# A change to a kernel

A Trainium2 kernel in raw Bass. Each change is traced through the code before it is run; then its result is given, and at the end why.

## The inputs

From the reference program:

~~~python
D_MODEL = 1024
BATCH = 1
SEQ = 512
DEPTH = 2
HEAD_DIM = 64
N_HEADS = D_MODEL // HEAD_DIM
N_MIXERS = 4
GROUP_HEADS = N_HEADS // N_MIXERS
GROUP_WIDTH = GROUP_HEADS * HEAD_DIM
D_FF = 4 * D_MODEL
NORM_EPS = 1e-6
Q_BLOCK = 128
NEG_INF = -1e30
FORCE = 1e30
TINY = 1e-30
N_BUCKETS = 32
MAX_DISTANCE = 128
N_BIAS_HEADS = 3 * GROUP_HEADS
MOBA_BLOCK = 256
MOBA_TOPK = 3
MOBA_Q_CHUNK = 64
NSA_KV_DIM = HEAD_DIM
CMP_LEN = 32
CMP_STRIDE = 16
CMP_HIDDEN = 256
SLC_LEN = 64
SLC_TOPN = 4
WINDOW = 512
DIFF_HALF = HEAD_DIM // 2
SPLIT_SIZES = ((GROUP_WIDTH,) * 3
               + (GROUP_WIDTH,) * 3
               + (GROUP_WIDTH,)
               + (NSA_KV_DIM,) * 6
               + (3 * GROUP_HEADS,)
               + (GROUP_WIDTH,) * 3)
D_IN = sum(SPLIT_SIZES)
D_FF_2 = 2816
D_POOL = 256
POOL_WINDOWS = (2, 4, 8, 16)
POOL_GROUP = D_POOL // len(POOL_WINDOWS)
D_CONV = 256
CONV_WIDTH = 3
NA_HEADS = 8
NA_HEAD_DIM = 64
D_NA = NA_HEADS * NA_HEAD_DIM
def setup_inputs(seed=0):
    out = dict(first_inputs(seed))
    for name, value in second_inputs(seed + 1).items():
        if name != "x":
            out[name + "_2"] = value
    return out
def setup_inputs(seed=0):
    import zlib
    import numpy as np
    out = dict(_drawn_inputs(seed))
    spreads = {}
    factors = {'cmp_pos_k': 23.094,
     'cmp_pos_v': 3.044,
     'diff_lambda': 15.2,
     'pool_scale_2': 3.249,
     'rpb_2': 64.0}
    for name, (base, spread) in spreads.items():
        noise = np.random.default_rng([zlib.crc32(name.encode()), seed]).standard_normal(out[name].shape)
        drawn = base * np.exp(spread * noise) if base else spread * noise
        out[name] = jnp.asarray(drawn.astype(out[name].dtype))
    for name, factor in factors.items():
        out[name] = (out[name] * factor).astype(out[name].dtype)
    return out
~~~

## The kernel

This version passes the check below. Parts that the changes do not touch are left out, as marked.

~~~python
import math
from collections import namedtuple
from contextlib import ExitStack
import numpy as np
import concourse.bass as bass
from concourse import mybir
ALU = mybir.AluOpType
ACT = mybir.ActivationFunctionType
AX = mybir.AxisListType
F32 = mybir.dt.float32
F32R = mybir.dt.float32r
P = 128
# ... lines 13 to 20 left out
PAIRS = HEADS // 2
# ... lines 22 to 51 left out
PART = 8
# ... lines 53 to 108 left out
Unit = namedtuple("Unit", "kind stage pair t part")
UNITS = [Unit("nsa", pair, pair, t, branch) for pair in range(PAIRS) for branch in range(2) for t in range(NT)]
UNITS += [Unit("stick", 2 + pair, pair, t, 0) for pair in range(PAIRS) for t in range(NT)]
UNITS += [Unit("diff", 4 + pair, pair, t, hh) for pair in range(PAIRS) for t in range(NT) for hh in range(2)]
UNITS += [Unit("moba", 6 + pair, pair, t, 0) for pair in range(PAIRS) for t in range(NT)]
N_UNITS = len(UNITS)
N_STEPS = N_UNITS + 3
STAGES_A = 8
FIRST = [min(u for u, x in enumerate(UNITS) if x.stage == stage) for stage in range(STAGES_A)]
LAST = [max(u for u, x in enumerate(UNITS) if x.stage == stage) for stage in range(STAGES_A)]
CHUNK = [4, 5, 0, 1, 6, 7, 2, 3]
def group_of(u):
    return UNITS[u].stage, UNITS[u].part if UNITS[u].kind == "nsa" else 0
GROUP_START = [max(v for v in range(u + 1) if v == 0 or group_of(v - 1) != group_of(v)) for u in range(N_UNITS)]
ENDS_GROUP = [u == N_UNITS - 1 or group_of(u) != group_of(u + 1) for u in range(N_UNITS)]
DIFFS = range(FIRST[4], LAST[5] + 1)
QUADS = range(DIFFS.start + 2, DIFFS.stop, 2)
def with_first_of_quad(u):
    return u - 1 in QUADS
QUADS_IN_OUTP = (FIRST[4] + 4, FIRST[5] + 4, FIRST[5] + 6)
def opens_pair(u):
    return u not in DIFFS and UNITS[u].t == 0
def score_cols(u):
    first = P if u not in DIFFS and UNITS[u].t == 1 else 0
    return slice(first, first + (UNITS[u].t + 1) * P)
# ... lines 134 to 144 left out
SLOT_OF = [ring_slot(u) for u in range(N_UNITS)]
READ_BY = [logits_slot(u) if u in STICKS else SLOT_OF[u] for u in range(N_UNITS)]
HELD_BY = [max([v for v in range(u) if READ_BY[v] == READ_BY[u]], default=None) for u in range(N_UNITS)]
SUMS_HELD_BY = [max([v for v in range(u) if v not in STICKS and SLOT_OF[v] == SLOT_OF[u]], default=None)
                if u in STICKS[0:2] else None for u in range(N_UNITS)]
# ... lines 150 to 165 left out
MAPS1 = NORMS1 = TRS1 = 2 * N_UNITS
def columns(**widths):
    at, out = 0, {}
# ... lines 169 to 172 left out
CONST, CONST_W = columns(ident=P, ones=P, neg_rows=12, head_ones=P, strict=SEQ, cover=N_SLC, past=NT * N_SLC,
# ... lines 174 to 177 left out
def emit(nc, x_in, weights, const_in, bucket_in, par1_in, par2_in, table_in, rpb_in, out):
    with ExitStack() as ctx:
# ... lines 180 to 183 left out
        bias_rows = nc.dram_tensor("bias_rows", (12, SEQ + P), F32, kind="Internal").ap()
        bias_scratch = nc.dram_tensor("bias_scratch", (12, P, SEQ + P), F32, kind="Internal").ap()
# ... lines 186 to 223 left out
        ident, ones = c("ident"), c("ones")
# ... lines 225 to 272 left out
        def weights_of(u):
            if u in STICKS:
                return logits_of(u)
            return ring[:, 2 * SLOT_OF[u]:2 * SLOT_OF[u] + 2, :]
# ... lines 277 to 320 left out
        trp = [bank("trans0"), bank("trans1")]
        outp, spare = bank("outp"), bank("spare")
        def quad_banks(u):
            return [*scp, trp[1], outp if u in QUADS_IN_OUTP else spare]
# ... lines 325 to 361 left out
        scores_ready, biased, exped, normed = sem("scores_ready"), sem("biased"), sem("exped"), sem("normed")
# ... lines 363 to 392 left out
        out_banks = [acc + trp, [spare, outp, scp[1], scp[0]]]
        def out_rows(half, t):
            return big[:, (2 * t + half) * SEQ:(2 * t + half + 1) * SEQ]
        def x_bank(t, half):
            return (acc, trp)[t % 2][half]
# ... lines 398 to 463 left out
        def _(pe):
# ... lines 465 to 500 left out
            def plain_groups(layer, gp):
                rnd, banks, gate = layer * ROUNDS1, acc + trp, A_AT["g"]
# ... lines 503 to 522 left out
                for j in range(gate + 1):
                    for k in range(NC):
# ... lines 525 to 529 left out
                        elif j == gate:
# ... lines 531 to 609 left out
            def attention(layer):
# ... lines 611 to 617 left out
                def piece(name, cuts=(2, 5, NC - 1)):
                    slot, to = open_piece(name)
                    order = MIX_ORDER if name == STREAM[-1] else range(NC)
                    for n, k in enumerate(order):
# ... lines 622 to 627 left out
                        elif name == STREAM[-1] and n == OUT_A - 1:
# ... lines 629 to 637 left out
                def turn_values(core):
# ... lines 639 to 641 left out
                    for t in range(NT):
                        mm = pe.transpose(spare[:, t * P:(t + 1) * P], vT[:, t * P:(t + 1) * P], ident)
# ... lines 644 to 660 left out
                for i, to in ((1, trp[0]), (2, trp[1])):
                    for t in range(NT):
                        mm = pe.transpose(to[:, t * P:(t + 1) * P], side[:, i, t * P:(t + 1) * P], ident)
                    mm.then_inc(ns_turned, 1)
                for t in range(NT):
                    for first in (0, GATE_LOW):
                        mm = pe.matmul(outp[:, t * P:t * P + 3 * HEADS], side[:, 3, t * P:(t + 1) * P],
                                       ident[:, first:first + 3 * HEADS], start=first == 0, stop=first > 0)
# ... lines 669 to 680 left out
                for h in range(2):
                    for part in range(2):
                        mm = pe.matmul(scp[1][:, h * HEAD:(h + 1) * HEAD], rows[:, 1, h * P:(h + 1) * P],
                                       ident[:, part * HEAD:(part + 1) * HEAD], start=part == 0, stop=part == 1)
# ... lines 685 to 693 left out
                    mm = pe.matmul(scp[1][:, 0:HEAD], h1v[:, h, :, :].rearrange("p a b -> p (a b)"),
                                   p1("w2v")[:, h * HEAD:(h + 1) * HEAD], start=h == 0, stop=h == 1)
                mm.then_inc(cmp_kv, 1)
                turn_values(1)
                for _ in range(3):
                    next(fill)
                pe.wait_ge(cmp_copied, layer + 1)
                for pair in range(PAIRS):
                    landed(f"p{pair}")
                for t in range(NT):
                    for pair in range(PAIRS):
                        to = (t * PAIRS + pair) * 2 * CMP_PAD
                        mm = pe.matmul(trp[0][:, to:to + 2 * CMP_PAD], side[:, 4 + pair, t * P:(t + 1) * P],
                                       kc_diag[:, :], start=True, stop=True)
                mm.then_inc(cmp_scores, 1)
                for _ in range(3):
                    next(fill)
                for n, src, to in ((0, pc, trp[1]), (1, pcg, trp[0])):
                    pe.wait_ge(pc_ready, layer * 2 + n + 1)
                    for t in range(NT):
                        mm = pe.transpose(to[:, t * P:(t + 1) * P], src[:, t, :, :].rearrange("p a b -> p (a b)"),
                                          ident)
                    mm.then_inc(pc_turned, 1)
                    if n == 0:
                        next(fill)
                        pe.wait_ge(pc_copied, layer * 2 + 1)
                        for t in range(NT):
                            mm = pe.matmul(scp[0][:, t * N_SLC:(t + 1) * N_SLC], pcT[:, t * P:(t + 1) * P],
                                           c("cover"), start=True, stop=True)
                        mm.then_inc(imp_ready, 1)
                rest_of(fill)
                def quad(u):
                    pair, t = UNITS[u].pair, UNITS[u].t
                    width = tiles_of(UNITS[u])
                    q, k, _ = cores[UNITS[u].stage - 2]
                    if u == FIRST[UNITS[u].stage]:
                        landed(f"q{2 + pair}")
                        landed(f"k{2 + pair}")
                    pe.wait_ge(biased, at + 2 * u)
                    pe.wait_ge(pt_ready, at + 2 * DIFFS.start)
                    if u in QUADS_IN_OUTP:
                        pe.wait_ge(stage_read, layer * STAGES_A + UNITS[u - 2].stage)
                    else:
                        pe.wait_ge(v_copied, layer * 6 + (6 if u > PIECE_STEP["v5"] + 2 else 5))
                    for n, bank in enumerate(quad_banks(u)):
                        rows_of = slice(DIFF_HALF * n, DIFF_HALF * (n + 1))
                        pe.matmul(bank[:, 0:width], q[rows_of, t * P:(t + 1) * P], k[rows_of, 0:width],
                                  start=True, stop=True).then_inc(scores_ready, 1)
                def scores(u):
                    if u in QUADS:
                        quad(u)
                    if u in QUADS or with_first_of_quad(u):
                        return
                    first_scores(u)
                    if opens_pair(u):
                        products(u + 1)
                def first_scores(u):
                    x = UNITS[u]
                    if u not in DIFFS and x.t == 1:
                        return
                    if u == 0:
                        pe.wait_ge(sel_done, layer + 1)
                        pe.wait_ge(ns_keys, layer * 2 + 2)
                    if x.kind != "nsa" and u == FIRST[x.stage]:
                        landed(f"q{x.stage - 2}")
                        landed(f"k{x.stage - 2}")
                    for b in range(2):
                        if u >= 1:
                            pe.wait_ge(biased, at + (2 * u + b - 1))
                        product(u, b)
                def products(u):
                    for b in range(2):
                        product(u, b)
                def product(u, b):
                    x = UNITS[u]
                    if x.kind == "nsa":
                        q, k, rows_of = side[:, 4 + x.pair, :], side[:, 1 + x.part, :], slice(HEAD * b, HEAD * (b + 1))
                    else:
                        q, k, _ = cores[x.stage - 2]
                        first = HEAD * x.part + DIFF_HALF * b if x.kind == "diff" else HEAD * b
# ... lines 774 to 791 stand in the diff
                        if x.kind != "nsa":
                            pe.wait_ge(v_copied, layer * 6 + (x.stage - 1))
                        if x.stage > 0:
                            pe.wait_ge(stage_read, layer * STAGES_A + x.stage)
                    pe.wait_ge(pt_ready, at + (2 * u + 2))
                    opens, closes = x.kind != "nsa" or x.part == 0, x.kind != "nsa" or x.part == 1
                    if x.kind == "nsa" and x.part == 0:
                        for hh in range(2):
                            lo = x.pair * P + HEAD * hh
                            pe.matmul(half_of(outp, hh)[:, :], vc_diag[:, lo:lo + HEAD], pcT[:, :],
                                      start=True, stop=False)
                        opens = False
                    for j in range(NT):
                        for hh in range(2):
                            if x.kind == "nsa":
                                v = (vs_nat, vw_nat)[x.part][:, j, HEAD:2 * HEAD]
                            else:
                                v = cores[x.stage - 2][2][:, j, HEAD * hh:HEAD * (hh + 1)]
                            mm = pe.matmul(half_of(outp, hh)[:, j * P:SEQ], v, turned_row(hh, j, j, NT),
                                           start=opens and j == 0, stop=closes and j == NT - 1)
                            if j == NT - 1:
                                mm.then_inc(pv_done, u + 1 - start)
                def out_group(d, order, first_block, first_piece, m):
                    pe.wait_ge(evacuated[m % 2], gp + m // 2)
                    for n, k in enumerate(order):
                        block = first_block + n
                        index = R_ATT * SLOTS + first_piece + block // NC
                        if block % NC == 0 or n == 0:
                            pe.wait_ge(split_done, done + (index + 1))
                        if d == 0:
                            pe.wait_ge(mix_lo, layer * NC + (MIX_ORDER.index(k) + 1))
                        w = slice(block % NC * P, (block % NC + 1) * P)
                        mm = three(acc[m % 2][:, :], index % SLOTS, w, k, n == 0, n == len(order) - 1)
                        if block % NC == NC - 1:
                            mm.then_inc(pieces_done, 1)
                        yield
                    if d % 2 == 0:
                        mm.then_inc(out_done, 1)
                def first_outs():
                    for d in range(NC):
                        yield from out_group(d, MIX_ORDER[0:OUT_A], d * OUT_A, 0, 24 + d)
# ... lines 833 to 841 stand in the diff
                        elif n < FILL_STEP.count(i) + OUT_STEP.count(i):
                            next(outs)
                    if i >= 3 and ENDS_GROUP[i - 3]:
                        values(i - 3)
# ... lines 846 to 852 stand in the diff
                                pe.wait_ge(biased, at + 2 * (i + 1))
                            turn_values(core)
                    for pair in range(PAIRS):
                        if i == LAST[4 + pair] + 5:
                            pe.wait_ge(v_copied, layer * 6 + 6)
                            pe.wait_ge(biased, at + 2 * i)
                            pe.wait_ge(df_sq, layer * PAIRS + pair + 1)
                            pe.matmul(spare[:, :], c("head_ones"), rows[:, 0, :], start=True, stop=True
                                      ).then_inc(df_sum, 1)
                rest_of(fill)
                rest_of(outs)
                for d in range(NC):
                    rest_of(out_group(d, MIX_ORDER[OUT_A:], d * OUT_B, OUT_A, 24 + NC + d))
                finish(pe, pe_end)
            def na_piece(layer, n):
                pe.wait_ge(evacuated[n % 2], layer * GPS2 + (GP_B2 + GP_NA + n // 2))
                pe.wait_ge(split_done, layer * (ROUNDS2 * SLOTS) + ((ROUND_B2 + ROUND_NA) * SLOTS + n + 1))
                slot, accum = n % SLOTS, acc[n % 2][:, :]
                for k in range(NC):
                    w = slice(k * P, (k + 1) * P)
                    pe.matmul(accum, wH[:, slot, w], opH[:, k, :], start=k == 0, stop=False)
                    pe.matmul(accum, wH[:, slot, w], opL[:, k, :], start=False, stop=False)
                    mm = pe.matmul(accum, wL[:, slot, w], opH[:, k, :], start=False, stop=k == NC - 1)
                    if k == NC - 1:
                        mm.then_inc(pieces_done, 1)
                    if k in (2, 5, NC - 1):
                        yield
            def na_turn_values(layer, pair):
                pe.wait_ge(v_ready, layer * NA_PAIRS + (DEPTH * 6 + pair + 1))
                for t in range(NT):
                    mm = pe.transpose(spare[:, t * P:(t + 1) * P], vT[:, t * P:(t + 1) * P], ident)
                mm.then_inc(v_turned, 1)
            def neighbourhood(layer):
                mb = layer * (2 * NA_UNITS) + DEPTH * MAPS1
                nb = layer * (2 * NA_UNITS) + DEPTH * NORMS1
                tb = layer * (2 * NA_UNITS) + DEPTH * TRS1
                gp = layer * GPS2 + (GP_B2 + GP_NA)
                def scores(u):
                    pair, t = u // NT, u % NT
                    q, kk, _ = na_qkv(pair)
                    k0, n = NA_TILES[t]
                    if t == 0:
                        for name in (f"q{pair}", f"k{pair}"):
                            pe.wait_ge(evacuated[NA_AT[name] % 2], gp + (NA_AT[name] // 2 + 1))
                    for hh in range(2):
                        if u >= 1:
                            pe.wait_ge(biased, mb + (2 * u + hh - 1))
                        pe.matmul(scp[hh][:, 0:n * P], q_tile(hh, t, q), half_of(kk, hh)[:, k0 * P:(k0 + n) * P],
                                  start=True, stop=True).then_inc(scores_ready, 1)
                def turn(u):
                    n = NA_TILES[u % NT][1]
                    for hh in range(2):
                        pe.wait_ge(normed, nb + (2 * u + hh + 1))
                        if u == 0 and hh == 1:
                            pe.wait_ge(evacuated[1], gp + SLOTS // 2)
                        if u >= 1:
                            pe.wait_ge(pt_ready, tb + (2 * u + hh - 1))
                        for j in range(n):
                            mm = pe.transpose(trp[hh][:, j * P:(j + 1) * P],
                                              prob[:, 2 * (u % 2) + hh, j * P:(j + 1) * P], ident)
                        mm.then_inc(transposed, 1)
                def values(pair):
                    v = na_qkv(pair)[2]
                    pe.wait_ge(v_copied, layer * NA_PAIRS + (DEPTH * 6 + pair + 1))
                    if pair > 0:
                        pe.wait_ge(pair_read, layer * NA_PAIRS + pair)
                    pe.wait_ge(pt_ready, tb + 2 * NT * (pair + 1))
                    for n, (key, first, last) in enumerate(NA_RUNS):
                        for hh in range(2):
                            mm = pe.matmul(outp[HEAD * hh:HEAD * (hh + 1), first * P:last * P], v_head(hh, v)(key),
                                           turned_row(hh, key, first, last), start=n == 0, stop=n == len(NA_RUNS) - 1)
                            if n == len(NA_RUNS) - 1:
                                mm.then_inc(pv_done, NT)
                def pool_products():
                    for i in range(2):
                        settle(pe, (pooled, layer * 2 + i + 1))
                        for g in range(2):
                            mm = pe.matmul(half_of(scp[i], g)[:, :], half_of(p2("pool_w"), g)[:, i * HEAD:(i + 1) * HEAD],
                                           half_of(side[:, i, :], g), start=True, stop=True)
                        mm.then_inc(pool_mm, 1)
# ... lines 933 to 935 left out
                four_groups(layer * SPLITS2 + SPLIT_B2, layer * ROUNDS2 + (ROUND_B2 + ROUND_NA), gp, acc + [outp, trp[1]])
                na_turn_values(layer, 0)
                fill = fills()
                for i in range(NA_STEPS):
                    if i < NA_UNITS:
                        scores(i)
# ... lines 942 to 946 left out
                    if 1 <= i <= NA_UNITS:
                        turn(i - 1)
# ... lines 949 to 953 left out
            def ffn(split, rounds, gps, hids, m):
                for part, (r_gu, n) in enumerate(zip(R_GU, PARTS2)):
                    if part == 0:
                        four_groups(split, rounds, gps, acc + trp)
# ... lines 958 to 969 left out
            def turn_x(t):
                pe.wait_ge(x_loaded[t], 16)
                for k in range(NC):
# ... lines 973 to 976 left out
                    mm = pe.transpose(x_bank(t, half)[:, k % SLOTS * P:(k % SLOTS + 1) * P], big[:, at:at + P], ident)
# ... lines 978 to 1028 left out
            for k in range(NC):
                half = k // SLOTS
                pe.wait_ge(out_ready, max(k + 1, half * (SLOTS + 2)))
                for t in range(NT):
                    mm = pe.transpose(out_banks[half][t][:, k % SLOTS * P:(k % SLOTS + 1) * P],
                                      xT[:, k, t * P:(t + 1) * P], ident)
# ... lines 1035 to 1037 left out
        def _(act):
# ... lines 1039 to 1061 left out
            def centred_squares(m, gp, rounds):
# ... lines 1063 to 1067 left out
                for k in range(NC):
# ... lines 1069 to 1072 left out
                    elif k == NC - 1:
# ... lines 1074 to 1117 left out
            def attention(layer):
# ... lines 1119 to 1125 left out
                def out_of(name):
# ... lines 1127 to 1131 left out
                    elif name[0] in "qk":
# ... lines 1133 to 1136 left out
                    elif name[0] == "p":
# ... lines 1138 to 1140 left out
                    src = trp[m % 2] if name in "wg" else acc[m % 2]
# ... lines 1142 to 1160 left out
                for i, to, src in ((1, vs_nat, trp[0]), (2, vw_nat, trp[1])):
# ... lines 1162 to 1208 left out
                copy(pcT, trp[1][:, :]).then_inc(pc_copied, 1)
                act.wait_ge(imp_ready, layer + 1)
                act.wait_ge(pc_turned, layer * 2 + 2)
                copy(pcT, trp[0][:, :]).then_inc(pc_copied, 1)
# ... lines 1213 to 1215 left out
                def exponential(u):
                    x, pb = UNITS[u], 2 * SLOT_OF[u]
                    width = tiles_of(x)
                    if x.kind == "stick":
# ... lines 1220 to 1236 left out
                def stick_weights(u):
                    t = logits_of(u)[:, :, 0:tiles_of(UNITS[u])]
                    act.wait_ge(sb_arg, layer * (PAIRS * NT) + (u - FIRST[2] + 1))
                    act.activation(t, t, ACT.Exp).then_inc(normed, 2)
                def turned_out(u):
                    x = UNITS[u]
                    if 0 < u == GROUP_START[u]:
                        act.wait_ge(pv_done, at + 2 * u)
                    for b in range(1 if x.kind == "diff" else 2):
                        act.wait_ge(transposed, at + (2 * u + 2 if x.kind == "diff" else 2 * u + b + 1))
                        copy(turned_tile(x.part if x.kind == "diff" else b, x.t, 0, x.t + 1), by_key(trp[b], x.t + 1)
                             ).then_inc(pt_ready, 2 if x.kind == "diff" else 1)
                def mix_high(n):
# ... lines 1250 to 1252 left out
                    elif n == OUT_A:
# ... lines 1254 to 1259 left out
                for i in range(N_STEPS):
                    if i < N_UNITS:
# ... lines 1262 to 1265 left out
                    if 2 <= i < N_UNITS + 2:
# ... lines 1267 to 1269 left out
                    if 1 <= i <= N_UNITS and UNITS[i - 1].kind == "stick":
# ... lines 1271 to 1310 left out
            def neighbourhood(layer):
                mb = layer * (2 * NA_UNITS) + DEPTH * MAPS1
                tb = layer * (2 * NA_UNITS) + DEPTH * TRS1
                def out_of(n):
# ... lines 1315 to 1317 left out
                    src, done = (outp if n == 2 else trp[1] if n == 3 else acc[n % 2])[:, :], evacuated[n % 2]
# ... lines 1319 to 1322 left out
                    elif name[0] == "k":
                        copy(kk.rearrange("p (c r) -> p r c", r=GRID_H), by_row).then_inc(done, 1)
                    elif name[0] == "v":
# ... lines 1326 to 1342 left out
                def turned_out(u):
# ... lines 1344 to 1346 left out
                    for hh in range(2):
                        act.wait_ge(transposed, tb + (2 * u + hh + 1))
                        copy(turned_tile(hh, u % NT, first, n), by_key(trp[hh], n)).then_inc(pt_ready, 1)
# ... lines 1350 to 1369 left out
            def ffn(stage, rounds, count, m, at, which):
# ... lines 1371 to 1376 left out
                for part, (r_gu, n) in enumerate(zip(R_GU, PARTS2)):
                    if part == 0:
                        for j, src in enumerate((acc[0], trp[0])):
# ... lines 1380 to 1448 left out
            for layer in range(DEPTH):
# ... lines 1450 to 1460 left out
                for k in OUT2_ORDER[NA_PAIRS - 1:]:
                    if k == 7:
                        act.wait_ge(pair_read, layer * NA_PAIRS + NA_PAIRS)
                    elif k in (2, 3):
# ... lines 1465 to 1476 left out
        def _(dve):
# ... lines 1478 to 1505 left out
            def scaled_out(layer, name):
                n = A_AT[name]
                dve.wait_ge(pieces_done, layer * (ROUNDS1 * SLOTS) + (n + 1))
                dve.tensor_tensor(side[:, n, :], (acc + trp)[n][:, :], rows[:, 0, :], ALU.mult
# ... lines 1510 to 1602 left out
            def attention(layer):
# ... lines 1604 to 1678 left out
                dve.tensor_tensor(flat(pcg), trp[0][:, :].rearrange("p (a n) -> p a n", n=CMP_PAD)[:, :, 0:N_CMP],
# ... lines 1680 to 1723 left out
                def add_bias(u):
                    x = UNITS[u]
                    width = tiles_of(x)
                    for b in range(2):
                        m = (2 * u + b) % STATS
                        waits = [(scores_ready, at + (2 * u + b + (3 if opens_pair(u) else 1)))]
                        if x.kind == "stick":
# ... lines 1731 to 1736 left out
                        if x.kind == "nsa" and x.part == 0:
                            waits.append((sel_ready, layer * (2 * PAIRS * NT) + (2 * (x.pair * NT + x.t) + b + 1)))
                            bias = sel_bias[:, b, 0:width]
                        else:
                            bias = t5_cols(stage_bias[x.stage], x.part if x.kind == "diff" else b, x.t)
                            if u == FIRST[x.stage] or x.kind == "nsa" and x.t == 0:
# ... lines 1743 to 1748 left out
                def weigh(u):
                    x, pb = UNITS[u], 2 * SLOT_OF[u]
                    width = tiles_of(x)
                    dve.wait_ge(exped, at + (2 * u + 2))
                    if x.kind == "stick":
# ... lines 1754 to 1764 left out
                    if u == STICKS.stop:
                        dve.wait_ge(normed, at + 2 * STICKS.stop)
# ... lines 1767 to 1769 left out
                    if x.kind == "moba":
                        dve.tensor_scalar(denom[:, col], denom[:, col], TINY, None, ALU.max)
                    else:
                        dve.scalar_tensor_tensor(denom[:, col], denom[:, col], TINY,
                                                 lam_over if x.kind == "diff" else over_gates[:, x.t, first:first + 2],
# ... lines 1775 to 1778 left out
                    if x.kind == "diff":
# ... lines 1780 to 1782 left out
                        dve.scalar_tensor_tensor(one, one, recip[:, m:m + 1], two, ALU.mult, ALU.subtract
                                                 ).then_inc(normed, 2)
                        return
                    for b in range(2):
                        a = ring[:, pb + b, 0:width]
                        dve.tensor_scalar(a, a, recip[:, m + b:m + b + 1], None, ALU.mult).then_inc(normed, 1)
# ... lines 1789 to 1831 left out
                for i in range(N_STEPS):
                    if i < N_UNITS:
                        add_bias(i)
                    if 1 <= i <= N_UNITS:
# ... lines 1836 to 1878 left out
            def neighbourhood(layer):
# ... lines 1880 to 1905 left out
                def normalise(u):
# ... lines 1907 to 1913 left out
                    for hh in range(2):
                        a = prob[:, (m + hh) % 4, 0:NA_KEYS[u % NT]]
                        dve.tensor_scalar(a, a, recip[:, (m + hh) % STATS:(m + hh) % STATS + 1], None, ALU.mult
                                          ).then_inc(normed, 1)
# ... lines 1918 to 1979 left out
            def ffn(stage, rounds, silu, m, which, at, par_at=None):
# ... lines 1981 to 1992 left out
                for part, (r_gu, n) in enumerate(zip(R_GU, PARTS2)):
                    if part == 0:
                        for j, src in enumerate((acc[1], trp[1])):
# ... lines 1996 to 2026 left out
            for layer in range(DEPTH):
# ... lines 2028 to 2038 left out
                def hidden_part(part):
                    rounds = layer * ROUNDS1 + part * R_PART1 + ROUND_MLP
                    tiles = layer * (PARTS1 * PART) + part * PART
                    for j in range(PART):
                        waits = [(pieces_done, rounds * SLOTS + (j + 1)), (rstd_ready, layer * 2 + 2)]
                        if j >= 2:
                            waits.append((relu_ready, tiles + (j - 1)))
# ... lines 2046 to 2051 left out
                        dve.wait_ge(relu_ready, tiles + j + 1)
# ... lines 2053 to 2082 left out
        def _(pool):
# ... lines 2084 to 2140 left out
            for layer in range(DEPTH):
# ... lines 2142 to 2152 left out
                for u, x in enumerate(UNITS):
                    if x.kind != "nsa" or x.part == 1:
                        continue
                    width = tiles_of(x)
                    before = max([v for v in range(u) if UNITS[v].part == 0], default=None)
# ... lines 2158 to 2212 left out
def _constants():
# ... lines 2214 to 2218 left out
    put("ident", np.eye(P))
# ... lines 2220 to 2247 left out
def _pieces(inputs):
# ... lines 2249 to 2254 left out
    at = np.concatenate([[0], np.cumsum(sizes)]).tolist()
    for l in range(DEPTH):
# ... lines 2257 to 2264 left out
        for name in A_ORDER:
# ... lines 2266 to 2268 left out
            elif name[0] == "p":
                put(cols(6, n))
            elif name in ("c", "s", "w"):
                put(cols(7 + 2 * "csw".index(name), 0))
            elif name == "g":
# ... lines 2274 to 2278 left out
        for order in (MIX_ORDER[0:OUT_A], MIX_ORDER[OUT_A:]):
            tiles = [w_out[k * P:(k + 1) * P, d * P:(d + 1) * P] for d in range(NC) for k in order]
            for n in range(0, len(tiles), NC):
                out.append(np.stack(tiles[n:n + NC], 1).reshape(-1))
# ... lines 2283 to 2334 left out
        at = (RPB_PAD - 1 + (np.arange(NA_HEADS) * RPB_H * RPB_W)[None, :, None, None]
              + ((GRID_H - 1 - row)[:, None, None, None] + np.arange(GRID_H)[None, None, :, None]) * RPB_W
              - col[:, None, None, None] + np.arange(NA_REACH)[None, None, None, :])
# ... lines 2338 to 2341 left out
def kernel(**inputs):
# ... lines 2343 to 2361 left out
    args = [nc.dram_tensor(n, a.shape, mybir.dt.from_np(a.dtype), kind="ExternalInput").ap() for n, a in arrays.items()]
    out = nc.dram_tensor("out_x", (SEQ, D_MODEL), F32, kind="ExternalOutput").ap()
# ... lines 2364 to 2366 left out
~~~

## The check

Each version is built for the chip and then run in the instruction-level simulator with its race detector on. The run must end, and the outputs must be finite and agree with the reference within bounds. A version can fail by a data race, a semaphore race, a deadlock, NaN or inf, wrong values, a read of memory that it has not written, or a refusal by the build. The simulator fills memory that was never written with NaN and refuses most reads of bytes that still belong to an earlier tile. The race detector takes semaphore waits and drains, with what follows from them, as order. Queue order serves between TensorE's matmuls and transposes, except in the row-tile case below; on another engine it does not order a compute instruction's write after an earlier compute instruction's read, whatever the distance. It also counts as data races, when nothing orders them, two engines on one PSUM bank and 32-partition quadrant, reads included; two matmuls from different row tiles of one tiling mode into one bank and quadrant; and two Pool instructions in which different Q7 cores both read or both write the same 16 partitions, the cores being counted from each operand's start partition. A wait on an engine's compute instruction covers its earlier compute instructions. Most reads of SBUF or PSUM bytes last written under another tensor's name are refused, padding included.

## Change 1, to the kernel above

~~~diff
--- before.py
+++ after.py
@@ -774,18 +774,29 @@
                         rows_of = slice(first, first + (DIFF_HALF if x.kind == "diff" else HEAD))
                     pe.matmul(scp[b][:, score_cols(u)], q[rows_of, x.t * P:(x.t + 1) * P], k[rows_of, 0:tiles_of(x)],
                               start=True, stop=True).then_inc(scores_ready, 1)
-                def turn(u):
+                def turn_tiles(u, b, tiles):
+                    for j in tiles:
+                        mm = pe.transpose(trp[b][:, j * P:(j + 1) * P], weights_of(u)[:, b, j * P:(j + 1) * P], ident)
+                    return mm
+                def turn_first(u):
                     x = UNITS[u]
                     if u == 0:
                         pe.wait_ge(pc_copied, layer * 2 + 2)
                     else:
                         pe.wait_ge(pt_ready, at + 2 * u)
-                    for b in range(1 if x.kind == "diff" else 2):
-                        pe.wait_ge(normed, at + (2 * u + 2 if x.kind == "diff" else 2 * u + b + 1))
-                        for j in range(x.t + 1):
-                            mm = pe.transpose(trp[b][:, j * P:(j + 1) * P],
-                                              weights_of(u)[:, b, j * P:(j + 1) * P], ident)
-                        mm.then_inc(transposed, 2 if x.kind == "diff" else 1)
+                    if x.kind != "diff":
+                        pe.wait_ge(normed, at + (2 * u + 1))
+                        turn_tiles(u, 0, range(x.t + 1)).then_inc(transposed, 1)
+                    elif x.t > 0:
+                        pe.wait_ge(normed, at + (2 * u + 2))
+                        turn_tiles(u, 0, range(x.t))
+                def turn_rest(u):
+                    x = UNITS[u]
+                    pe.wait_ge(normed, at + (2 * u + 2))
+                    if x.kind != "diff":
+                        turn_tiles(u, 1, range(x.t + 1)).then_inc(transposed, 1)
+                    else:
+                        turn_tiles(u, 0, [x.t]).then_inc(transposed, 2)
                 def values(u):
                     x, start = UNITS[u], GROUP_START[u]
                     if start == FIRST[x.stage]:
@@ -833,9 +844,8 @@
                 fill, outs = pieces(STREAM, range(NC)), first_outs()
                 for _ in range(LEAD):
                     next(fill)
+                scores(0)
                 for i in range(N_STEPS):
-                    if i < N_UNITS:
-                        scores(i)
                     for n in range(2):
                         if n < FILL_STEP.count(i):
                             next(fill)
@@ -846,7 +856,11 @@
                     for n in range(2, FILL_STEP.count(i) + OUT_STEP.count(i) - (LEAD if i == 0 else 0)):
                         next(fill if n < FILL_STEP.count(i) else outs)
                     if 2 <= i < N_UNITS + 2:
-                        turn(i - 2)
+                        turn_first(i - 2)
+                    if i + 1 < N_UNITS:
+                        scores(i + 1)
+                    if 2 <= i < N_UNITS + 2:
+                        turn_rest(i - 2)
                     for core in range(2, 6):
                         if i == PIECE_STEP.get(f"v{core}", -2) + 2:
                             if core == 5:
~~~

### Trace

Step 1. The hunks in order.
- Hunk 1 splits `turn(u)` into `turn_first(u)` and `turn_rest(u)`, with the helper `turn_tiles`. It touches `trp[0]`, `trp[1]`, `normed`, `pt_ready` and `transposed`. For a non-diff unit the first half turns b=0 into `trp[0]`, and the second turns b=1 into `trp[1]`. For a diff unit tiles 0 to t-1 go first and tile t last, all into `trp[0]`.
- Hunk 2 puts `scores(0)` ahead of the loop and removes `scores(i)` from the head of step i. It touches `scp`, `scores_ready` and `biased`.
- Hunk 3 places `scores(i + 1)` between `turn_first(i - 2)` and `turn_rest(i - 2)`. Through `quad` it also touches `trp[1]`, `outp`, `spare`, `pt_ready`, `stage_read` and `v_copied`.

Step 2. Unit numbers. SEQ 512 over P 128 gives NT = 4, and eight stages with two pairs give PAIRS = 2. Nsa takes 2*2*4 = 16 units, 0 to 15. Stick takes 8, 16 to 23. Diff takes 16, 24 to 39. Moba takes 8, 40 to 47. So `DIFFS` is range(24, 40), `QUADS` is 26, 28, ..., 38, and `QUADS_IN_OUTP` is (28, 36, 38). `N_STEPS` is 51.

Step 3. Hunk 1, counts for a non-diff unit. Does `transposed` still reach the values the Scalar engine waits on? `turn_first(u)` adds 1, giving at+2u+1, and `turn_rest(u)` adds 1, giving at+2u+2. `turned_out` waits for `2 * u + b + 1`, the same pair. For b=1 the old code waited on `normed` at 2u+2, and `turn_rest` waits on that value as well. The order b=0 then b=1 is kept, so the counts agree.

Step 4. Hunk 1, counts for a diff unit. With t = 0, `turn_first` only waits on `pt_ready`, and `turn_rest` waits on `normed` at 2u+2, turns tile 0 and adds 2. With t = 3, tiles 0, 1 and 2 go first, then tile 3 with the increment of 2. `turn_tiles(u, 0, range(x.t))` is called only when t > 0, so `mm` is always bound. The increment sits on the last transpose, and matmuls complete in program order on TensorE, so it covers the earlier tiles. The operands and tiles are those of the old loop.

Step 5. Hunk 2, first trips. `scores(0)` runs `first_scores(0)` and, since `opens_pair(0)` holds, `products(1)`. That is four products, b=0 and b=1 of units 0 and 1. Only fills stood before it in the old code, and the LEAD fills still do. At step 0, `scores(1)` returns in `first_scores` because t is 1, and `opens_pair(1)` is false. At step 1, `scores(2)` waits for `biased` at 3 and 4, which is unit 1. DVE reaches `add_bias(1)` once its products exist, and those were issued with unit 0. Nothing later on the PE queue is visibly needed there. The ring reuse waits of `add_bias` are left out, and the definition of `ring_slot` too, so whether a slot's holder could be unit i-2 stays unsettled.

Step 6. A middle trip, i = 20. The PE issues `turn_first(18)`, `scores(21)` and `turn_rest(18)`. Unit 21 is stick with t = 1, so its scores came with unit 20 in step 19. At i = 21, `scores(22)` waits `biased` at 43 and 44 and writes only `scp[0]` and `scp[1]`. `turn_rest(19)` writes `trp[1]`. These banks differ, and the biased waits guard the reuse of `scp`.

Step 7. The first trip on which `scores` leaves `scp`: i + 1 = 26, that is i = 25. The PE queue in this step holds:
- `turn_first(23)`: waits `pt_ready` at+46 and `normed` at+47, turns b=0 into `trp[0]`, and brings `transposed` to at+47.
- `scores(26)`: 26 is in `QUADS`, so `quad(26)` runs.
- `turn_rest(23)`: waits `normed` at+48, turns b=1 into `trp[1]`, and brings `transposed` to at+48.

`quad(26)` contains `pe.wait_ge(pt_ready, at + 2 * DIFFS.start)`, which is at+48. Who raises `pt_ready` to at+48?

Step 8. `pt_ready` is raised in `turned_out` on the Scalar engine: 1 per b for non-diff units, 2 for diff, so two per unit. Units 0 to 22 bring it to at+46. Unit 23 adds one for b=0 (at+47) and one for b=1 (at+48). The copy for b=1 comes after `act.wait_ge(transposed, at + (... 2 * u + b + 1))`, with u = 23 and b = 1: at+48. Only `turn_rest(23)` can raise `transposed` to at+48, and it stands behind `quad(26)` on the same queue.

Step 9. Could anything else supply the count? Unit 24 could add 2, but its `turned_out` follows unit 23's on the Scalar queue, and its transposes come at PE step 26. The neighbourhood's increments use the base `DEPTH*TRS1` and belong to the second stack of layers. Could the wait be skipped? It is unconditional in `quad`, and the PE sequencer waits in program order; the reordering that the Trainium skill's TensorE page describes only pulls LDWEIGHTS ahead, and MATMULs keep order. In the old order `turn(23)` was whole in step 25 and `scores(26)` headed step 26, so at+48 could be met. The cycle is: PE at `quad(26)` needs `pt_ready` 48, the Scalar engine needs `transposed` 48, and that needs the PE past `quad(26)`. Its existence does not depend on NT or PAIRS: the first quad is `DIFFS.start + 2`, issued in step `DIFFS.start + 1`, which turns unit `DIFFS.start - 1`.

Step 10. Could a race be reported before step 25 of layer 0? `turn_first(u)` keeps the `pt_ready` at+2u wait, which frees both `trp` banks for unit u, and `turn_rest(u)` comes behind it. `scores` before unit 26 write only `scp`, under `biased` waits. `values(i - 3)` precedes both turn halves as before. No unguarded bank appears.

Step 11. Remaining places, briefly. For later quads, such as `quad(28)` in step 27, the `pt_ready` wait stays at+48, and `turn_rest` of a diff unit writes only `trp[0]`, while the quad writes `trp[1]`. For `quad(28)` the `stage_read` wait may also shift against `values`, but this lies past the stop. `turn_values(5)` waits `biased` at 2(i+1) and now follows `scores(i + 1)`; the run does not get far enough for it to matter.

Step 12. Weighing. The certain fault is the wait cycle at step 25 of layer 0, present on every schedule. The ring reuse question is unsettled, but a holder that close would also end in a hang. The forecast is a deadlock, with the PE held at `pt_ready >= at + 48` in `quad(26)`.

Verdict before the run: it deadlocks (chance of passing: 2 in 100).

### Result

The version deadlocked.

~~~text
DeadlockException: Deadlock detected!
simulate(): machine quiescent with 7 timeline(s) still parked — deadlock:
  Core 0: PE waits for ACT, ACT waits for PE.
  The program has branches, so an instruction said to be still to come may never run.
  Core 0: PE is stuck at I-2026 (EventSemaphore, just before kernel.py:740): pt_ready (Sem191) is 47 and must be >= 48. ACT I-13503 (Activation, kernel.py:1054) would add 1, but ACT is stuck at it; 176 more instructions would add to it.
  Core 0: ACT is stuck at I-13503 (Activation, kernel.py:1054): transposed (Sem190) is 47 and must be >= 48. PE I-2035 (Matmult, kernel.py:779) would add 1, but comes 8 instructions after I-2026, where PE is stuck; 176 more instructions would add to it.
  Core 0: SP is stuck at I-23226 (FusedRegOps, just before kernel.py:415): split_done (Sem117) is 33 and must be >= 34. DVE I-16841 (TensorTensor, kernel.py:1623) would add 1, but comes 27 instructions after I-16808, where DVE is stuck; 273 more instructions would add to it.
  Core 0: PL is stuck at I-22614 (TensorTensor, kernel.py:2187): chunk_squared (Sem163) is 0 and must be >= 2. ACT I-13736 (Activation, kernel.py:1320) would add 1, but comes 137 instructions after I-13503, where ACT is stuck; 15 more instructions would add to it.
  Core 0: DVE is stuck at I-16808 (EventSemaphore, just before kernel.py:1761): scores_ready (Sem184) is 52 and must be >= 53. PE I-2027 (Matmult, kernel.py:740) would add 1, but comes 1 instruction after I-2026, where PE is stuck; 203 more instructions would add to it.
~~~

## Trying a fix

Steps 7 to 9 found it: PE stands in quad(26) with pt_ready 47 of 48, ACT with transposed 47 of 48. Quads need their old step head, since `turn_values(5)` in spare, waiting for `biased` at 2 * (i + 1), must also precede the next quad.

~~~diff
--- before.py
+++ after.py
@@ -847,4 +847,6 @@
                 scores(0)
                 for i in range(N_STEPS):
+                    if i in QUADS:
+                        scores(i)
                     for n in range(2):
                         if n < FILL_STEP.count(i):
@@ -858,5 +860,5 @@
                     if 2 <= i < N_UNITS + 2:
                         turn_first(i - 2)
-                    if i + 1 < N_UNITS:
+                    if i + 1 < N_UNITS and i + 1 not in QUADS:
                         scores(i + 1)
                     if 2 <= i < N_UNITS + 2:
~~~

quad(26) now follows turn_rest(23), so pt_ready can reach 48; every quad keeps its old place against values and turn_values. The other scores stay between the halves, and each unit is still issued once. What remains is scores(40) in step 39, ahead of turn_rest(37): unit 39's bias or the landed pieces may wait on left-out lines. The nsa and stick units already ran this way, so a pass is likely. Chance of passing: 87 in 100.

The patched version passed the check.

The pass confirms the cure of the cycle in the simulator; the patched version was not run on a chip. It adds more order than was shown to be needed. "Quads need their old step head" and "must also precede the next quad" are guesses beyond `quad(26)`: `PIECE_STEP` is left out, and quads 28, 36 and 38 avoid `spare`. Six further quads give up the move, and among diff units only 37 and 39 keep scores between their turn halves.

## Why change 1 failed

An engine cannot pass a wait on its own queue to reach the increment that the wait depends on. That follows from the code and the message. Before the change, `turn(23)` was whole before the head of step 26. The `pt_ready` wait stays, and keeps the quad's write of `trp[1]` behind ACT's last read. The Trainium skill's page on debugging hangs lists unsatisfiable semaphore waits as a cause, so a chip would hang too (not run).

The trace in hindsight. The forecast of a deadlock was right, with the right cause. Steps 7 and 8 decided it, and both hold.

Step 5 left the ring reuse waits open because `ring_slot` and parts of `add_bias` are left out. From unit 3 on, the patched version still issues the scores that belong to no quad between the turn halves and passes, which settles the doubt for those units in the simulator. Step 12's "would also end in a hang" about that reuse was a guess. Step 11's remarks on `stage_read` and `turn_values(5)` stay open, since the patched version puts the later quads back at their step heads.

To carry over. When an in-order queue's work is issued one step earlier, or slipped between two halves of a split block, compare every wait in the moved call with the increments that depend on the half now behind it. Do this also at the first unit of a special kind, such as the first `quad`, where a wait not seen in the ordinary trips appears.
